# A change to a kernel

A Trainium2 kernel in Tile. Each change is traced through the code before it is run; then its result is given, and at the end why.

## The inputs

From the reference program:

~~~python
D_MODEL = 1024
BATCH = 1
SEQ = 256
DEPTH = 2
GRID_W = 64
CTX_LEN = 256
N_MIXERS = 2
CHUNK = 128
D_FF = 2816
FFN_RES = 0.5
NORM_EPS = 1e-6
N_MOD = 9
M_HEADS = 8
M_DK = D_MODEL // 16
M_DV = D_MODEL // M_HEADS
M_QK = M_HEADS * M_DK
M_V = M_HEADS * M_DV
CONV_W = 5
M_IN = 2 * M_QK + 2 * M_V + 4 * M_HEADS
M_INIT = -1e30
R_HEADS = 4
R_DK = D_MODEL // R_HEADS
R_DV = 2 * R_DK
R_QK = R_HEADS * R_DK
R_V = R_HEADS * R_DV
R_IN = 2 * R_QK + 2 * R_V
ROPE_BASE = 10000.0
N_A = (DEPTH + 1) // 2
N_B = DEPTH // 2
kernel_name = "hybrid_mlstm_retention_macaron_dit"
F32 = jnp.float32
_drawn_inputs = setup_inputs
def setup_inputs(seed: int = 0) -> dict:
    key = jax.random.key(seed)
    ks = jax.random.split(key, 20)
    nrm = lambda k, shape, s: jax.random.normal(k, shape, F32) * s
    x = nrm(ks[0], (BATCH, SEQ, D_MODEL), 1.0)
    c = nrm(ks[1], (BATCH, D_MODEL), 1.0)
    ctx = nrm(ks[2], (BATCH, CTX_LEN, D_MODEL), 1.0)
    c_ctx = nrm(ks[3], (D_MODEL,), 1.0)
    mod_w = nrm(ks[4], (DEPTH, D_MODEL, N_MOD * D_MODEL), 0.5 * D_MODEL ** -0.5)
    mod_b = nrm(ks[5], (DEPTH, N_MOD * D_MODEL), 0.01)
    norm_g = 1.0 + nrm(ks[6], (DEPTH, 3, D_MODEL), 0.01)
    ffn_w13 = nrm(ks[7], (DEPTH, 2, D_MODEL, 2 * D_FF), D_MODEL ** -0.5)
    ffn_w2 = nrm(ks[8], (DEPTH, 2, D_FF, D_MODEL), D_FF ** -0.5)
    m_w_in = nrm(ks[9], (N_A, D_MODEL, M_IN), D_MODEL ** -0.5)
    f_bias = jnp.linspace(3.0, 6.0, M_HEADS, dtype=F32)
    zero_h = jnp.zeros((M_HEADS,), F32)
    m_gate_b = jnp.concatenate([zero_h, f_bias, zero_h, f_bias]) + nrm(ks[10], (N_A, 4 * M_HEADS), 0.1)
    m_conv_w = nrm(ks[11], (N_A, CONV_W, 2 * M_QK), CONV_W ** -0.5)
    m_norm_g = 1.0 + nrm(ks[12], (N_A, M_V), 0.01)
    m_w_out = nrm(ks[13], (N_A, M_V, D_MODEL), M_V ** -0.5)
    r_w_in = nrm(ks[14], (N_B, D_MODEL, R_IN), D_MODEL ** -0.5)
    decay0 = jnp.log(jnp.exp2(5.0 + jnp.arange(R_HEADS, dtype=F32)) - 1.0)
    r_decay = decay0 + nrm(ks[15], (N_B, 2, R_HEADS), 0.05)
    r_norm_g = 1.0 + nrm(ks[16], (N_B, R_V), 0.01)
    r_w_out = nrm(ks[17], (N_B, R_V, D_MODEL), R_V ** -0.5)
    final_g = 1.0 + nrm(ks[18], (D_MODEL,), 0.01)
    return {"x": x, "c": c, "ctx": ctx, "c_ctx": c_ctx, "mod_w": mod_w, "mod_b": mod_b,
            "norm_g": norm_g, "ffn_w13": ffn_w13, "ffn_w2": ffn_w2, "m_w_in": m_w_in,
            "m_gate_b": m_gate_b, "m_conv_w": m_conv_w, "m_norm_g": m_norm_g, "m_w_out": m_w_out,
            "r_w_in": r_w_in, "r_decay": r_decay, "r_norm_g": r_norm_g, "r_w_out": r_w_out,
            "final_g": final_g}
def setup_inputs(seed=0):
    import zlib
    import numpy as np
    out = dict(_drawn_inputs(seed))
    spreads = {}
    factors = {'mod_b': 3.616, 'norm_g': 8.0, 'm_norm_g': 8.0, 'r_norm_g': 8.0, 'final_g': 5.807}
    for name, (base, spread) in spreads.items():
        noise = np.random.default_rng([zlib.crc32(name.encode()), seed]).standard_normal(out[name].shape)
        drawn = base * np.exp(spread * noise) if base else spread * noise
        out[name] = __import__('jax').numpy.asarray(drawn.astype(out[name].dtype))
    for name, factor in factors.items():
        out[name] = (out[name] * factor).astype(out[name].dtype)
    return out
~~~

## The kernel

This version passes the check below. Parts that the changes do not touch are left out, as marked.

~~~python
from contextlib import ExitStack
import numpy as np
import concourse.bacc as bacc
import concourse.bass as bass
import concourse.tile as tile
from concourse import mybir
from concourse.bass_utils import run_bass_kernel_spmd
F32 = mybir.dt.float32
F32R = mybir.dt.float32r
AF = mybir.ActivationFunctionType
ALU = mybir.AluOpType
AX = mybir.AxisListType
PSUM = bass.MemoryType.PSUM
DM = 1024
KT = 8
DFF = 2816
NT = 512
EPS = 1e-6
NEG = -1e30
def shape_consts():
    i = np.arange(128)
    s, t = i[:, None], i[None, :]
    ident = np.eye(128)
    up = (s <= t) * 1.0
    low = (s >= t) * 1.0
    c1 = np.concatenate([ident, up, low], 1).astype(np.float32)
# ... lines 27 to 38 left out
    A = {k: np.asarray(v) for k, v in inputs.items()}
# ... lines 40 to 71 left out
def build(nc, tc, dr, out):
    V, S, G, TE = nc.vector, nc.scalar, nc.gpsimd, nc.tensor
    es = ExitStack()
    def pool(name, bufs=1, st=es, **k):
        return st.enter_context(tc.tile_pool(name=name, bufs=bufs, **k))
    const = pool("const")
    raws = pool("raws", 3)
    wsp = pool("wsp", 4)
# ... lines 80 to 83 left out
    psA = pool("psA", 4, space=PSUM)
    psY = pool("psY", 4, space=PSUM)
    def bankA():
        return psA.tile([128, 512], F32, name="A", tag="A")
    def bankY():
        return psY.tile([128, 512], F32, name="Y", tag="Y")
    def t2k(dtype=F32, n=512):
        return tmp.tile([128, 520], dtype, name="t", tag="t")[:, :n]
    def in_order():
        return tc.manual_schedule(engines={mybir.EngineType.PE})
    def seg(s):
        return slice(s * 256, s * 256 + 256)
    V.memset(fill.tile([128, 24], F32, name="fill"), 0.0)
    V.memset(const.tile([128, 8], F32, name="fill0"), 0.0)
    ident = const.tile([128, 128], F32, name="ident")
    nc.gpsimd.dma_start(out=ident, in_=dr["c1"][:, 0:128])
    ones = const.tile([128, 128], F32, name="ones")
    V.memset(ones, 1.0)
    mhalf = const.tile([128, 16], F32, name="mhalf")
    V.memset(mhalf, -0.5)
    VT = const.tile([128, 72], F32, name="VT")
    sv = ExitStack()
    VB = pool("vb", 1, sv, side="right").tile([128, 192], F32, name="VB")
    XT = const.tile([128, KT, NT], F32, name="XT")
    xh = const.tile([128, KT, NT], F32R, name="xh")
    xl = const.tile([128, KT, NT], F32R, name="xl")
# ... lines 110 to 114 left out
    FG = VT[:, 64:72]
# ... lines 116 to 118 left out
    def split2(src, hi, lo):
        S.activation(out=hi, in_=src, func=AF.Copy)
        def low():
            return V.tensor_tensor(out=lo, in0=src, in1=hi.bitcast(F32), op=ALU.subtract)
        return U["low"].append(low) if "low" in U else low()
    def mm3(ps, l, r, first, last):
        TE.matmul(ps, l[0], r[0], start=first, stop=False)
        TE.matmul(ps, l[0], r[1], start=False, stop=False)
        return TE.matmul(ps, l[1], r[0], start=False, stop=last)
    def rstd_of(ms, n, scale):
# ... lines 129 to 135 stand in the diff
        keep = k in (0, 6, 7)
        sq = nrm.tile([128, 256], F32, name="nacc" if keep else "nsq", bufs=4 if keep else 2)
        S.activation(out=sq, in_=src, func=AF.Square)
        if keep:
            N.setdefault(s, []).append(sq)
        else:
            G.tensor_tensor(out=N[s][0], in0=N[s][0], in1=sq, op=ALU.add)
    def norm_rstd(N, s, ps):
        for t in range(2):
            for i, a in enumerate(N[s]):
                TE.matmul(ps[:, 256 + t:257 + t], a[:, t * 128:(t + 1) * 128], ones[:, 0:1],
                          start=(i == 0), stop=(i == len(N[s]) - 1))
        return rstd_of(ps[:, 256:258], 2, 1.0 / DM)
    def norm_bcast(r, ps):
        for t in range(2):
            TE.matmul(ps[:, t * 128:(t + 1) * 128], r[:, t:t + 1].to_broadcast([128, 128]), ident,
                      start=True, stop=True)
        return ps[:, 0:256]
    def norm_apply(s, l, j, bc, ks=range(KT)):
        for k in ks:
            x, h, lo = XT[:, k, seg(s)], xh[:, k, seg(s)], xl[:, k, seg(s)]
            t = t2k(n=256)
            g_, b_ = GP[l][:, s, j, k:k + 1], MD[l][:, s, 24 * j + k:24 * j + k + 1]
            if k % 2:
                V.tensor_tensor(out=t, in0=x, in1=bc, op=ALU.mult)
                u = t2k(n=256)
                S.activation(out=u, in_=t, func=AF.Identity, scale=g_, bias=b_)
                split2(u, h, lo)
            else:
                V.scalar_tensor_tensor(out=t, in0=x, scalar=g_, in1=bc, op0=ALU.mult, op1=ALU.mult)
                S.activation(out=h, in_=t, func=AF.Identity, bias=b_)
                V.scalar_tensor_tensor(out=lo, in0=t, scalar=b_, in1=h.bitcast(F32), op0=ALU.add, op1=ALU.subtract)
    def norm_seg(N, s, l, j, steps=False):
        ps = bankA() if s == 0 else bankY()
        r = []
        def sums():
            r.append(norm_rstd(N, s, ps))
        def rest():
            norm_apply(s, l, j, norm_bcast(r[0], ps))
        if steps:
# ... lines 176 to 181 stand in the diff
    def mods_finish(l, ns, ws):
        for n in ns[::2]:
            j, e = n // 6, n // 2 % 3
            for w in ws:
                m = MD[l][:, w, n * 4:n * 4 + 8]
                if e == 1:
                    V.scalar_tensor_tensor(out=GP[l][:, w, j], in0=m, scalar=1.0,
                                           in1=NG[:, (l * 3 + j) * 8:(l * 3 + j) * 8 + 8], op0=ALU.add, op1=ALU.mult)
                if e == 2:
                    V.tensor_scalar(out=GT[l][:, w, j], in0=m, scalar1=(1.0 if j == 1 else 0.5), scalar2=None,
                                    op0=ALU.mult)
    def mod_pieces(groups, mp):
        pieces = [(l, g, f) for l, g in groups for f in range(g[0] * 4, g[-1] * 4 + 4)]
        raw = {}
        def need(l, f):
            return (1,) if l == 1 and f >= 40 else (0, 1)
        def load(i):
            l, g, f = pieces[i]
            raw[i] = mp["r"].tile([128, DM], F32, name="mr", tag="mr")
            nc.sync.dma_start(out=raw[i], in_=dr["mod_t"][l, f * 128:(f + 1) * 128, :])
        def add(i):
# ... lines 203 to 206 left out
            for w in need(l, f):
                V.tensor_tensor_reduce(out=mp["j"], in0=raw[i], in1=mp["c"][:, w], scale=1.0,
# ... lines 209 to 213 left out
        def piece(i):
            def fn(W):
                with tc.issue_after(state["lo"].ins):
# ... lines 217 to 219 left out
    def spread(res, extra, marks):
        mixed, done = [], 0
        for i, r in enumerate(res):
            mixed.append(r)
# ... lines 224 to 230 left out
    def ffn(l, which, segs, groups, on_tile, on_seg, first="seg"):
# ... lines 232 to 236 left out
        P = {}
        res = []
# ... lines 239 to 241 left out
        def start(W):
            if groups:
                mp["r"] = pool("mr", 3, st)
                if first == "k":
                    mp["c"], mp["j"] = U["mc"], U["mj"]
                else:
                    mp["c"] = mc = pool("mc", 1, st).tile([128, 2, DM], F32, name="mc")
                    mp["j"] = pool("mj", 1, st).tile([128, DM], mybir.dt.bfloat16, name="mj")
                    nc.gpsimd.dma_start(out=mc.rearrange("p w k -> p (w k)"), in_=dr["cc"].to_broadcast([128, 2 * DM]))
                    for w in range(2):
                        S.activation(out=mc[:, w], in_=mc[:, w], func=AF.Silu)
            P["g"] = pool("g", 12, st)
            P["s"] = pool("s", 4, st)
        if first != "k":
            res.append((start, None, None))
        parts = ((0, 10), (10, 12))
        for d0, nd in parts:
            for p in range(d0, d0 + nd, 2):
                sv = {}
                for ab in range(2):
                    col = ab * DFF + p * 128
                    src = w13[:, col:col + 256].rearrange("(k p) c -> p k c", p=128)
                    def half(W, hf, p=p, ab=ab, sv=sv, cols=None, mid=True):
                        if hf == 0 and ("ps", ab) not in sv:
                            sv["ps", ab] = {m: bankY() if first == "k" and p == 2 and ab == 0 else bankA() for m in range(2)}
                        ps = sv["ps", ab]
# ... lines 268 to 271 left out
                        for k, m in order:
                            mm3(ps[m][:, b:e], [W(i, k)[:, m * 128:(m + 1) * 128] for i in range(2)],
                                (xh[:, k, b:e], xl[:, k, b:e]), k == 0, k == KT - 1)
                        if hf == 0 and mid:
                            W.mid()
                    def done(p=p, ab=ab, sv=sv):
                        ps = sv["ps", ab]
                        for m in range(2):
                            if ab == 0:
                                sv[m] = P["s"].tile([128, 512], F32, name="s", tag="s")
                                S.activation(out=sv[m][:, a:z], in_=ps[m][:, a:z], func=AF.Silu)
                            else:
                                g = P["s"].tile([128, 512], F32, name="s", tag="s")
                                V.tensor_tensor(out=g[:, a:z], in0=sv[m][:, a:z], in1=ps[m][:, a:z], op=ALU.mult)
# ... lines 286 to 292 left out
                        done()
                    def fn_seg(W, ab=ab, half=half, done=done, sv=sv):
                        sv["W", ab], sv["half", ab], sv["done", ab] = W, half, done
                        for hf in range(2):
                            half(W, hf, cols=(0, 256), mid=ab == 0)
                        if ab:
                            for x in range(2):
                                for hf in range(2):
                                    sv["half", x](sv["W", x], hf, cols=(256, 512), mid=False)
                                if x == 0:
                                    W.mid()
# ... lines 304 to 311 stand in the diff
                            res += [(start, None, None)] + late
                    else:
                        by_seg = p == 0 and first == "seg" and len(segs) > 1
                        res.append((fn_seg, src, "k2n" if ab else "kn") if by_seg else
                                   (fn, src, "kn" if p == 0 and first == "seg" else "k" + narrow))
            ku = [(k, min(4, d0 + nd - k)) for k in range(d0, d0 + nd, 4)]
            fin = d0 == parts[-1][0]
            for mg in range(2):
                Y = {}
                for k0, nk in ku:
# ... lines 322 to 325 left out
                    last = k0 == ku[-1][0]
                    stop = last or (pair and k0 == ku[-3][0])
# ... lines 328 to 342 left out
                    def fn(W, k0=k0, nk=nk, mg=mg, Y=Y, f=f, last=last, fin=fin, stop=stop):
                        if f:
                            Y.update({m: bankY() for m in range(4)})
                        def done(m):
                            for s in segs:
                                accum(mg * 4 + m, Y[m][:, seg(s)], GT[l][:, :, j], s)
                                if fin and last:
                                    on_tile(s, mg * 4 + m)
                        products(W, Y, a, z, k0, nk, f, stop, done, W)
                        if last and fin and mg == 1:
                            on_seg(segs[0])
                    def fn0(W, k0=k0, nk=nk, Y=Y):
                        Y.update({m: bankA() for m in range(4)})
                        Y["W"] = W, k0, nk
                        products(W, Y, 0, 256, k0, nk, True, False, None, W)
                    def fn1(W, k0=k0, nk=nk, Y=Y):
# ... lines 359 to 366 left out
                        Y.update({m: bankY() for m in range(4)})
                        with tc.issue_after(i.ins), in_order():
# ... lines 369 to 372 left out
                    if pair and k0 >= ku[-2][0]:
                        res.append((fn1, src, "k2n") if last else (fn0, src, "kn"))
                    else:
                        res.append((fn, src, "k" + narrow))
        n = len(res)
        if groups:
            ex = mod_pieces(groups, mp)
            own = len(groups[0][1]) * 4 if (l, 6 * j + 4) == (groups[0][0], groups[0][1][0]) else 0
            res = spread(res, ex, [(2, 0)] + [(11, own)] * (own > 0) + [(n - 5, len(ex))])
        res.append((lambda W: st.close(), None, None))
        if first == "k":
            res.append((lambda W: sm.close(), None, None))
        return res
    def logsig(dst, src, n):
        sp = t2k()
        z, w, q, m = [sp[:, i * n:(i + 1) * n] for i in range(4)]
        S.activation(out=z, in_=src, func=AF.Abs)
        S.activation(out=z, in_=z, func=AF.Exp, scale=-1.0)
        V.tensor_scalar(out=w, in0=z, scalar1=2.0, scalar2=None, op0=ALU.add)
        V.reciprocal(out=w, in_=w)
        V.tensor_tensor(out=w, in0=w, in1=z, op=ALU.mult)
        V.tensor_tensor(out=q, in0=w, in1=w, op=ALU.mult)
        V.tensor_scalar(out=z, in0=q, scalar1=1.0 / 15, scalar2=1.0 / 13, op0=ALU.mult, op1=ALU.add)
# ... lines 396 to 398 left out
        V.tensor_tensor(out=z, in0=z, in1=w, op=ALU.mult)
        V.tensor_scalar(out=m, in0=src, scalar1=0.0, scalar2=None, op0=ALU.min)
        V.scalar_tensor_tensor(out=dst, in0=z, scalar=-2.0, in1=m, op0=ALU.mult, op1=ALU.add)
# ... lines 402 to 410 left out
    def mlstm(on_tile, on_seg):
        win = dr["m_in"]
        st = ExitStack()
        res = []
        X = {}
        def start(W):
# ... lines 417 to 422 left out
            wg = t2k(n=256).rearrange("p (k c) -> p k c", k=KT)
            nc.gpsimd.dma_start(out=wg, in_=win[:, 3072:3104].rearrange("(k p) c -> p k c", p=128))
            qk = [p.tile([128, 2, 2, NT], F32, name=f"qk{h}", tag=f"qk{h}") for h in range(2)]
            X["q"], X["k"] = [z[:, 0] for z in qk], [z[:, 1] for z in qk]
# ... lines 427 to 431 left out
            wgh = X["p2"].tile([128, KT, 128], F32R, name="b4", tag="b4")
            wgl = X["p2"].tile([128, KT, 128], F32R, name="b4", tag="b4")
            G.memset(wgh.bitcast(F32), 0.0)
            G.memset(wgl.bitcast(F32), 0.0)
            split2(wg, wgh[:, :, 0:32], wgl[:, :, 0:32])
            X["wg"] = (wgh, wgl)
        res.append((start, None, None))
        def qk(u):
            src = win[:, u * 256:(u + 1) * 256].rearrange("(k p) c -> p k c", p=128)
            def products(W, pp, b, e, mid):
                for hf in range(2):
                    ks = range(hf * 4, hf * 4 + 4)
                    for k, m in ([(k, m) for k in ks for m in range(2)] if e - b == 256 else
                                 [(k, m) for m in range(2) for k in ks]):
                        mm3(pp[m][:, b:e], [W(i, k)[:, m * 128:(m + 1) * 128] for i in range(2)],
                            (xh[:, k, b:e], xl[:, k, b:e]), k == 0, k == KT - 1)
                    if hf == 0 and mid:
                        W.mid()
            def fn(W):
                pp = {m: bankA() for m in range(2)}
                if u == 0:
                    X["first"] = W, pp
                    products(W, pp, 0, 256, True)
                elif u == 2:
# ... lines 456 to 461 stand in the diff
                    conv(2, pp)
                else:
                    products(W, pp, 0, 512, True)
                    conv(u, pp)
            def conv(u, pp):
                for m in range(2):
                    c = u * 2 + m
                    pad = t2k(n=520).rearrange("p (s t) -> p s t", s=2)
                    G.memset(pad[:, :, 0:2], 0.0)
                    G.memset(pad[:, :, 258:260], 0.0)
                    S.activation(out=pad[:, :, 2:258], in_=pp[m].rearrange("p (s t) -> p s t", s=2), func=AF.Copy)
                    cv = t2k()
                    cs = cv.rearrange("p (s t) -> p s t", s=2)
                    V.tensor_scalar(out=cs, in0=pad[:, :, 0:256], scalar1=CW[:, c:c + 1], scalar2=None, op0=ALU.mult)
                    for w in range(1, 5):
                        V.scalar_tensor_tensor(out=cs, in0=pad[:, :, w:w + 256], scalar=CW[:, w * 8 + c:w * 8 + c + 1],
                                               in1=cs, op0=ALU.mult, op1=ALU.add)
                    S.activation(out=X["q" if c < 4 else "k"][c % 4 // 2][:, c % 2, :], in_=cv, func=AF.Silu)
            return (fn, src, "kn" if u == 0 else "k2n" if u == 2 else "k")
        def vo(u):
            Y = {}
            r = []
            for kh in range(2):
                src = win[kh * 512:(kh + 1) * 512, 1024 + u * 512:1024 + (u + 1) * 512].rearrange(
                    "(k p) c -> p k c", p=128)
                def fn(W, kh=kh):
                    if kh == 0:
                        for t in range(4):
                            Y[t] = bankY()
                        if u < 2:
                            if u:
                                X["v"][u] = X["p"].tile([128, 4, 4, 129], F32, name=f"v{u}")
                            G.memset(X["v"][u][:, :, :, 128:129], 1.0)
                        else:
                            X["so"][u - 2] = X["p"].tile([128, 4, 512], F32, name=f"so{u}")
                            ng = X["p"].tile([128, 512], F32, name="ng", tag="ng")
                            nc.gpsimd.dma_start(
                                out=ng, in_=dr["m_ng"][:, (u - 2) * 512:(u - 1) * 512].to_broadcast([128, 512]))
                            G.tensor_scalar(out=ng, in0=ng, scalar1=0.5, scalar2=None, op0=ALU.mult)
                            X["ng"] = ng
                    token_major(W, Y, range(4), kh)
                    for t in range(4):
                        if kh == 1:
                            if u < 2:
                                S.activation(out=X["v"][u][:, t, :, 0:128],
                                             in_=Y[t].rearrange("p (h e) -> p h e", h=4), func=AF.Copy)
                            else:
                                so = X["so"][u - 2][:, t, :]
                                S.activation(out=so, in_=Y[t], func=AF.Tanh, scale=0.5)
                                V.scalar_tensor_tensor(out=so, in0=so, scalar=1.0, in1=X["ng"],
                                                       op0=ALU.add, op1=ALU.mult)
                r.append((fn, src, "k"))
            return r
        def wout(hh, u):
# ... lines 516 to 539 left out
            def fn(W):
                products(W, {m: bankY() for m in range(4)}, u, 0, 512, done((0, 1)), W)
            def fn0(W):
                X["W"] = W
                products(W, {m: bankA() for m in range(4)}, 0, 0, 256, done((0,)), W)
            def fn1(W):
                W0 = X["W"]
                i = products(W, {m: bankA() for m in range(4)}, 1, 0, 256, done((0,)))
                norm = on_seg(0, True)
                with tc.issue_after(i.ins), in_order():
                    products(W0, {m: bankY() for m in range(4)}, 0, 256, 512, done((1,)), among=norm)
                    W.mid()
                    products(W, {m: bankY() for m in range(4)}, 1, 256, 512, done((1,)))
                on_seg(1)
# ... lines 554 to 560 stand in the diff
        res += v3[:1] + [part(intra, 0, 1)] + v3[1:] + [wout(0, 0), part(intra, 1, 1), wout(0, 1)]
        res += [part(fin, 0, 1), part(fin, 1, 1), wout(1, 0), wout(1, 1)]
        res.append((lambda W: st.close(), None, None))
        return res
    def gates(X):
        p = X["p"]
        ps = bankY()
        wgh, wgl = X["wg"]
        for k in range(KT):
            mm3(ps, (wgh[:, k, :], wgl[:, k, :]), (xh[:, k, :], xl[:, k, :]), k == 0, k == KT - 1)
        gr = t2k()
        S.activation(out=gr[:32], in_=ps[:32], func=AF.Identity, bias=X["gb"])
        gb = bankA()
        ps = gb[:, 0:128]
        for t in range(4):
            TE.transpose(ps[:, t * 32:(t + 1) * 32], gr[:32, t * 128:(t + 1) * 128], ident[:32, :32])
        pv = ps.rearrange("p (s c d g) -> p d s g c", s=2, c=2, d=2)
        gt = t2k(n=128)
# ... lines 579 to 585 left out
        ps = gb[:, 128:256]
        TE.matmul(ps[:, 0:32], X["up"], lf[:, 0:32], start=True, stop=True)
        TE.matmul(ps[:, 32:64], X["low"], lf[:, 32:64], start=True, stop=True)
        TE.matmul(ps[0:1, 64:128], ones[:, 0:1], lf, start=True, stop=True)
        b = p.tile([128, 64], F32, name="b")
        V.tensor_copy(out=b, in_=ps[:, 0:64])
        bl = p.tile([1, 64], F32, name="bl")
        V.tensor_copy(out=bl, in_=ps[0:1, 64:128])
        a = p.tile([128, 64], F32, name="a")
        V.tensor_tensor(out=a, in0=ig, in1=b, op=ALU.subtract)
        ps = gb[:, 256:448]
        TE.transpose(ps[:64, 0:128], a, ident)
        cmt = t2k()
        cm = [cmt[:64, 0:256], cmt[:64, 256:512]]
        G.memset(cmt[:64], -3e38)
        V.tensor_copy(out=cm[0][:, 64:192], in_=ps[:64, 0:128])
        al = p.tile([64, 1], F32, name="al")
        V.reduce_max(out=al, in_=cm[0][:, 64:192], axis=AX.X)
        TE.matmul(ps[0:1, 128:192], al, ident[:64, :64], start=True, stop=True)
        alr = p.tile([1, 64], F32, name="alr")
        V.tensor_copy(out=alr, in_=ps[0:1, 128:192])
# ... lines 607 to 625 left out
        ps = gb[:, 0:129]
        TE.matmul(ps[:, 0:128], ones[0:1, :], rows.rearrange("p a r -> p (a r)"), start=True, stop=True)
        TE.matmul(ps[:64, 128:129], rows[:, 0, :], ones[0:1, 0:1], start=True, stop=True)
        mm = p.tile([128, 128], F32, name="mm")
        V.tensor_copy(out=mm, in_=ps[:, 0:128])
        mpc = p.tile([64, 1], F32, name="mpc")
        V.tensor_copy(out=mpc, in_=ps[:64, 128:129])
        nw = t2k(n=256)[:64].rearrange("p (a t) -> p a t", a=2)
        nm = nw[:, 0]
        V.tensor_scalar(out=nm, in0=cmax, scalar1=mpc, scalar2=-1.0, op0=ALU.max, op1=ALU.mult)
        S.activation(out=nw[:, 1], in_=nm, func=AF.Exp, bias=mpc)
# ... lines 637 to 640 left out
        V.tensor_tensor(out=ws, in0=a, in1=mm[:, 64:128], op=ALU.subtract)
        S.activation(out=ws, in_=ws, func=AF.Exp)
        wp = p.tile([128, 64], F32, name="wp")
        V.tensor_tensor(out=wp, in0=mm[:, 0:64], in1=mm[:, 64:128], op=ALU.subtract)
        S.activation(out=wp, in_=wp, func=AF.Exp)
        ps = gb[:, 256:320]
        TE.transpose(ps[:, 0:64], nm, ident[:64, :64])
        em = p.tile([128, 64], F32, name="em")
        V.tensor_tensor(out=em, in0=ps[:, 0:64], in1=b, op=ALU.subtract)
        S.activation(out=em, in_=em, func=AF.Exp)
        X.update(a=a, nwd=nwd, ws=ws, wp=wp, em=em)
    def ktok(X, hh):
        kt = X["p"].tile([128, 4, 256], F32, name="kt", tag="kt")
        for tt in range(2):
            ps = bankA()
            for t in range(2):
                for m in range(2):
                    TE.transpose(ps[:, (t * 2 + m) * 128:(t * 2 + m + 1) * 128],
                                 X["k"][hh][:, m, (tt * 2 + t) * 128:(tt * 2 + t + 1) * 128], ident)
            S.activation(out=kt[:, tt * 2:tt * 2 + 2, :].rearrange("p t c -> p (t c)"), in_=ps, func=AF.Copy)
        X["kt"] = kt
    def states(X, hh):
        kt, v = X["kt"], X["v"][hh]
        for n in range(3):
            for d in range(2):
# ... lines 666 to 668 left out
                kw = t2k(n=256)
# ... lines 670 to 674 left out
                ps = bankA()[:, :258].rearrange("p (i e) -> p i e", i=2)
                for h in range(4):
                    o = (h % 2) * 64
                    TE.matmul(ps[o:o + 64, h // 2, :], kw[:, h * 64:(h + 1) * 64], v[:, t, h, :], start=True, stop=True)
# ... lines 679 to 688 left out
    def intra(X, s, hh):
        q, k, v = X["q"][hh], X["k"][hh], X["v"][hh]
        ti = [slice(s * 256 + c * 128, s * 256 + c * 128 + 128) for c in range(2)]
        sb = [bankA() for _ in range(2)]
        with in_order():
            for i in range(2):
                for c in range(2):
                    for g in range(2):
                        x, o = (i * 2 + c) * 128, g * 64
                        TE.matmul(sb[g][:, x:x + 128], k[o:o + 64, i, ti[c]], q[o:o + 64, i, ti[c]],
# ... lines 699 to 702 left out
        for d in range(2):
# ... lines 704 to 706 left out
            WI = t2k().rearrange("p (i t) -> p i t", i=2)
# ... lines 708 to 712 left out
            G.affine_select(out=E, in_=E, pattern=[[0, 8], [sg, 128]], base=0, channel_multiplier=-sg,
                            compare_op=ALU.is_ge, fill=NEG)
            for x in range(8):
                S.activation(out=E[:, x], in_=E[:, x], func=AF.Exp, bias=X["a"][:, r0 + x:r0 + x + 1])
# ... lines 717 to 722 left out
            for c in range(2):
                n = s * 2 + (c ^ d)
                hv = hs[:, c].rearrange("p (i g) e -> p g i e", g=2)
                pb = [bankA()[:, :258].rearrange("p (i e) -> p i e", i=2) for _ in range(2)]
                with in_order():
                    for g in range(2):
                        for i in range(2):
                            TE.matmul(pb[g][:, i, :], E[:, i * 4 + g * 2 + c], v[:, s * 2 + c, 2 * i + g, :],
                                      start=(i == 0 or n == 0), stop=(n == 0))
                    for i in range(2 * (n > 0)):
                        for g in range(2):
                            o = g * 64
                            TE.matmul(pb[g][:, i, :], WI[o:o + 64, i, c * 128:c * 128 + 128], X["C", d, n - 1][o:o + 64, i],
                                      start=False, stop=(i == 1))
                for g in range(2):
                    dn = small.tile([128, 2], F32, name="dn")
                    S.activation(out=dn, in_=pb[g][:, :, 128], func=AF.Abs)
# ... lines 740 to 742 left out
                    for i in range(2):
                        if d == 0:
                            S.activation(out=hg[:, i, :], in_=pb[g][:, i, 0:128], func=AF.Copy, scale=dn[:, i:i + 1])
# ... lines 746 to 748 left out
    def fin(X, s, hh):
# ... lines 750 to 759 left out
        r = rstd_of(mv[:, :, 1], 8, 1.0)
        nb = small.tile([128, 8], F32, name="nb")
        V.scalar_tensor_tensor(out=nb, in0=mv[:, :, 0], scalar=-1.0, in1=r, op0=ALU.mult, op1=ALU.mult)
        for h in range(8):
# ... lines 764 to 766 left out
            else:
                S.activation(out=hx[:, h, :], in_=hx[:, h, :], func=AF.Identity, scale=r[:, h:h + 1],
                             bias=nb[:, h:h + 1])
        for c in range(2):
            t = s * 2 + c
            hf = hs[:, c].rearrange("p h e -> p (h e)")
            G.tensor_tensor(out=hf, in0=hf, in1=X["so"][hh][:, t, :], op=ALU.mult)
            ps = bankA()
            for h in range(4):
                TE.transpose(ps[:, h * 128:(h + 1) * 128], hs[:, c, h, :], ident)
# ... lines 777 to 779 left out
    def retention(on_tile, on_seg):
        win = dr["r_in"]
        st = ExitStack()
        res = []
        X = {}
# ... lines 785 to 802 left out
        def rope(hl, pe, po):
# ... lines 804 to 808 left out
            G.tensor_tensor(out=dst[:, 0, :], in0=t[0], in1=t[1], op=ALU.subtract)
            t = [t2k(n=256) for _ in range(2)]
            V.tensor_tensor(out=t[0], in0=pe, in1=X["sin"], op=ALU.mult)
            V.tensor_tensor(out=t[1], in0=po, in1=X["cos"], op=ALU.mult)
            G.tensor_tensor(out=dst[:, 1, :], in0=t[0], in1=t[1], op=ALU.add)
            split2(dst, *hl)
        def proj_k(h):
            X[h] = H = {}
            def fn(W):
                H["k"] = pair("k", [128, 2, NT])
                pp = [bankA() for _ in range(2)]
                for b, z in ([(0, 256), (256, 512)] if h == 0 else [(0, 512)]):
                    for hf in range(2):
                        ks = range(hf * 4, hf * 4 + 4)
                        for k, e in ([(k, e) for k in ks for e in range(2)] if h == 0 else
                                     [(k, e) for e in range(2) for k in ks]):
                            mm3(pp[e][:, b:z], [W(i, k)[:, e, :] for i in range(2)],
                                (xh[:, k, b:z], xl[:, k, b:z]), k == 0, k == KT - 1)
# ... lines 827 to 833 left out
        def proj_q(h):
            H = X[h]
            def fn(W):
                H["q"] = [z[:, 16:528].rearrange("p (e t) -> p e t", e=2) for z in pair("q", [128, 576])]
                pp = [bankA() for _ in range(2)]
                for hf in range(2):
                    for e in range(2):
                        for k in range(hf * 4, hf * 4 + 4):
                            mm3(pp[e][:, 0:256], [W(i, k)[:, e, :] for i in range(2)],
                                (xh[:, k, 256:512], xl[:, k, 256:512]), k == 0, k == KT - 1)
# ... lines 844 to 847 left out
        def proj_vg(h, vg):
# ... lines 849 to 852 left out
            for kh in range(2):
                src = win[kh * 512:(kh + 1) * 512, c0 + h * 512:c0 + (h + 1) * 512].rearrange("(k p) c -> p k c", p=128)
                def fn(W, kh=kh):
                    if kh == 0:
# ... lines 857 to 860 left out
                            H["ng"] = X["p2"].tile([128, 512], F32, name="ng", tag="ng")
                            nc.gpsimd.dma_start(
                                out=H["ng"], in_=dr["r_ng"][:, h * 512:(h + 1) * 512].to_broadcast([128, 512]))
                        for t in tt:
                            Y[t] = bankY()
                    token_major(W, Y, tt, kh)
                    for t in tt:
                        if kh == 1:
                            if vg == 0:
                                split2(Y[t], *(z[:, t, :] for z in H["v"]))
                            else:
                                g = H["g"][:, t - 2, :]
                                S.activation(out=g, in_=Y[t], func=AF.Silu)
                                G.tensor_tensor(out=g, in0=g, in1=H["ng"], op=ALU.mult)
                r.append((fn, src, "k"))
            return r
        def decay(h):
            def fn(W):
                D = X["p"].tile([128, 4, 256], F32, name="D", tag="D")
                lg0, lg1 = X["lg"][:, h:h + 1], X["lg"][:, 4 + h:5 + h]
                for i in range(2):
                    t = t2k(n=256)
                    kw0 = dict(bias=X["nl"][:, h:h + 1]) if i else {}
                    kw1 = dict(bias=X["nl"][:, 4 + h:5 + h]) if i else {}
                    S.activation(out=D[:, i, :], in_=X["a0"], func=AF.Exp, scale=lg0, **kw0)
                    S.activation(out=t, in_=X["b0"], func=AF.Exp, scale=lg1, **kw1)
                    G.tensor_tensor(out=D[:, i, :], in0=D[:, i, :], in1=t, op=ALU.add)
                dx = D[:, 2:4, :].rearrange("p a t -> p (a t)")
                t = t2k()
                S.activation(out=dx, in_=X["pos"], func=AF.Exp, scale=lg0)
                S.activation(out=t, in_=X["neg"], func=AF.Exp, scale=lg1)
                G.tensor_tensor(out=dx, in0=dx, in1=t, op=ALU.mult)
                for i in range(2):
                    z = D[:, 2 + i, i * 128:(i + 1) * 128]
                    G.tensor_tensor(out=z, in0=z, in1=ident, op=ALU.add)
                X[h]["D"] = D
            return (fn, None, None)
        def scores(h):
            def fn(W):
# ... lines 900 to 902 left out
                for b in range(2):
                    ps = bankA()
                    with in_order():
# ... lines 906 to 910 left out
                    t = t2k()
# ... lines 912 to 916 left out
        def values(h):
            def fn(W):
                H = X[h]
                H["y"] = {}
                for t in range(2):
                    ps = bankY()
# ... lines 923 to 929 left out
                    r = rstd_of(mv[:, 1:2], 1, 1.0)
# ... lines 931 to 935 left out
        def turn(h):
            def fn(W):
# ... lines 938 to 940 left out
                for t in range(2):
                    ps = bankA()
                    for m in range(4):
                        X["last"] = TE.transpose(ps[:, m * 128:(m + 1) * 128], H["y"][t][:, m * 128:(m + 1) * 128], ident)
# ... lines 945 to 948 left out
        def outp(h):
            r = []
            for u in range(2):
                src = dr["r_out"][h * 512:(h + 1) * 512, u * 512:(u + 1) * 512].rearrange("(k p) c -> p k c", p=128)
                def fn(W, u=u):
                    yh, yl = X[h]["yT"]
                    ps = {m: bankA()[:, :256] for m in range(4)}
# ... lines 956 to 968 left out
                r.append((fn, src, "kn"))
            return r
        def behind(step):
            def fn(W):
                with tc.issue_after(X["last"].ins):
                    step[0](W)
            return (fn,) + step[1:]
        for h in range(4):
            res += [proj_k(h), decay(h), proj_q(h)]
            if h:
                res.append(turn(h - 1))
            v = proj_vg(h, 0)
            g = proj_vg(h, 1)
            res += [v[0], scores(h), v[1]]
            if h:
                o = outp(h - 1)
                res += (g + [values(h), o[0], turn(3), behind(o[1])]) if h == 3 else (o + g + [values(h)])
            else:
                res += g + [values(h)]
        res += outp(3)
        res.append((lambda W: st.close(), None, None))
        return res
    N0, N1, N2, N3, N4, N5, N6 = ({} for _ in range(7))
    s0, sm = ExitStack(), ExitStack()
    U = {}
    def mod_load(k):
        U["w", k] = w = U["pw"].tile([128, KT, 256], F32, name="w", tag="w")
        nc.sync.dma_start(out=w.rearrange("p c f -> p (c f)"), in_=dr["mod_s"][k])
    def first_load(n, h):
        src = steps[wsteps[n]][1]
        if h == 0:
            raw[n] = raws.tile([128, 2048], F32, name="raw", tag="raw")
        nc.sync.dma_start(out=raw[n][:, h * 1024:(h + 1) * 1024].rearrange("p (a b) -> p a b", a=4),
                          in_=src[:, h * 4:h * 4 + 4])
    def mod_sums(k):
        U["m", k] = ps = bankY()
        for c in range(KT):
            g = c % 4 * 32
            TE.matmul(ps[g:g + 32, 0:256], U["sc"][:, c], U["w", k][:, c], start=(c < 4), stop=(c >= 4))
        U["s", k] = sm_ = U["ps2"].tile([128, 256], F32, name="sm", tag="sm")
        S.activation(out=sm_, in_=ps[:, 0:256], func=AF.Copy)
    def mod_turn(k):
        ps = U["m", k]
        for e in range(2):
            TE.matmul(ps[:, 256 + 2 * e:258 + 2 * e], U["s", k][:, e * 128:(e + 1) * 128], CMB, start=True, stop=True)
        V.tensor_scalar(out=MD[0][:, :, k], in0=ps[:, 256:258], scalar1=MB[:, k:k + 1], scalar2=None, op0=ALU.add)
        V.tensor_scalar(out=GP[0][:, :, 0, k], in0=ps[:, 258:260], scalar1=U["mb1"][:, k:k + 1], scalar2=NG[:, k:k + 1],
                        op0=ALU.add, op1=ALU.mult)
    def normed(k, bc, between=None):
        t = t2k()
        for s in range(2):
            V.scalar_tensor_tensor(out=t[:, seg(s)], in0=XT[:, k, seg(s)], scalar=GP[0][:, s, 0, k:k + 1], in1=bc[:, seg(s)],
                                   op0=ALU.mult, op1=ALU.mult)
            U["hi", k] = S.activation(out=xh[:, k, seg(s)], in_=t[:, seg(s)], func=AF.Identity, bias=MD[0][:, s, k:k + 1])
        if between:
            between()
        for s in range(2):
            U["lo", k] = V.scalar_tensor_tensor(out=xl[:, k, seg(s)], in0=t[:, seg(s)], scalar=MD[0][:, s, k:k + 1],
# ... lines 1027 to 1032 stand in the diff
                          start=(k == 0 and i == 0 and x is xh), stop=(k == KT - 1 and x is xl))
    def first_stage():
        U["p"] = p = pool("st0", 1, s0)
        U["pw"] = pool("st1", 6, s0)
        U["ps2"] = pool("st2", 2, s0)
        pc = pool("sc", 1, sm, side="right")
        U["mc"] = mc = pc.tile([128, 2, DM], F32, name="mc")
        U["mj"] = pc.tile([128, DM], mybir.dt.bfloat16, name="mj")
        for k in range(0, KT, 2):
            nc.sync.dma_start(out=XT[:, k:k + 2, :], in_=dr["xt"][:, k:k + 2, :])
        nc.sync.dma_start(out=VT, in_=dr["vec"])
# ... lines 1044 to 1046 left out
        first_load(1, 0)
        for k in (1, 2, 3, 4):
            mod_load(k)
        first_load(0, 1)
        first_load(1, 1)
        for k in (5, 6, 7):
            mod_load(k)
        nc.sync.dma_start(out=mc.rearrange("p w k -> p (w k)"), in_=dr["cc"].to_broadcast([128, 2 * DM]))
        warm = p.tile([128, NT], F32R, name="warm")
        V.memset(warm.bitcast(F32), 1.0)
        U["sc"] = sc = p.tile([128, KT, 32], F32, name="scz")
# ... lines 1058 to 1066 stand in the diff
            S.activation(out=sq, in_=XT[:, k, :], func=AF.Square)
            if k:
                V.tensor_tensor(out=acc, in0=acc, in1=sq, op=ALU.add)
        S.activation(out=sc[:, :, 0:2], in_=VT[:, 0:16].rearrange("p (w k) -> p k w", w=2), func=AF.Silu)
        U["mb1"] = mb1 = p.tile([128, 8], F32, name="mb1")
        V.tensor_scalar(out=mb1, in0=MB[:, 8:16], scalar1=1.0, scalar2=None, op0=ALU.add)
        ps = bankY()
        for t in range(4):
            TE.matmul(ps[:, t:t + 1], acc[:, t * 128:(t + 1) * 128], ones[:, 0:1], start=True, stop=True)
        r = rstd_of(ps[:, 0:4], 4, 1.0 / DM)
        mod_sums(0)
        ps = bankY()
# ... lines 1079 to 1084 stand in the diff
        normed(0, ps, lambda: [f() for f in low])
        bc = p.tile([128, NT], F32, name="bc")
        S.activation(out=bc, in_=ps, func=AF.Copy)
        first_k(0, 0)
        split(1, 0)
        mod_sums(1)
        first_k(1, 0)
        mod_turn(1)
        normed(1, bc)
        mod_sums(2)
        mod_turn(2)
        for k in range(1, KT):
            if k + 1 < KT:
                normed(k + 1, bc)
            first_k(0, k)
            if k + 2 < KT:
                mod_sums(k + 2)
            if k == 2:
                split(0, 1)
                split(1, 1)
            first_k(1, k)
            if k + 2 < KT:
                mod_turn(k + 2)
# ... lines 1108 to 1139 stand in the diff
    f00 = ffn(0, 0, both, [(0, range(4, 6)), (0, range(6, 10)), (0, range(10, 16))], *into(N1, 0, 1), first="k")
    steps = f00[:2] + [(lambda W: s0.close(), None, None)]
    steps += f00[2:]
    steps += mlstm(*into(N2, 0, 2))
# ... lines 1144 to 1151 stand in the diff
    AHEAD = 3
    def load(n):
        _, src, mode = steps[wsteps[n]]
        a, b = src.shape[1], src.shape[2]
        r = raws.tile([128, 2048], F32, name="raw", tag="raw")
        nc.sync.dma_start(out=r[:, :a * b].rearrange("p (a b) -> p a b", a=a), in_=src)
        raw[n] = r
    def split(n, half):
        _, src, mode = steps[wsteps[n]]
        a, b = src.shape[1], src.shape[2]
# ... lines 1162 to 1165 left out
        hi = wsp.tile([128, 1088], F32R, name="wh", tag="wh")[:, o:o + na * b]
        lo = wsp.tile([128, 1088], F32R, name="wl", tag="wl")[:, o:o + na * b]
        src_ = raw[n][:, half * 1024:half * 1024 + na * b]
        if mode[:2] == "eo":
# ... lines 1170 to 1172 left out
            state["lo"] = split2(src_, hv, lv)
            halves[n, half] = (hv, lv)
        else:
            state["lo"] = split2(src_, hi, lo)
            halves[n, half] = tuple(z.rearrange("p (a b) -> p a b", a=na) for z in (hi, lo))
    todo = []
    for n in range(len(wsteps)):
        if steps[wsteps[n]][2] != "raw":
            todo += [(n, 0), (n, 1)]
    state = {"loaded": 0, "split": 0}
    def split_to(h):
        while state["split"] < len(todo) and 2 * todo[state["split"]][0] + todo[state["split"]][1] < h:
            if todo[state["split"]][0] >= state["loaded"]:
                break
            split(*todo[state["split"]])
            state["split"] += 1
# ... lines 1189 to 1195 left out
    for i, (fn, src, mode) in enumerate(steps):
# ... lines 1197 to 1200 left out
        if mode == "own":
            state["loaded"] = n + 1
            fn(Unit(n, src))
            continue
        while state["loaded"] < len(wsteps) and state["loaded"] < n + (AHEAD + 1 if n > 1 else 1):
            load(state["loaded"])
            state["loaded"] += 1
        with ExitStack() as late:
            if n == 2:
                for z in ("hi", "lo"):
                    late.enter_context(tc.issue_after(U[z, 7].ins))
# ... lines 1212 to 1214 left out
~~~

## The check

Each version is built for the chip and then run in the instruction-level simulator with its race detector on. The run must end, and the outputs must be finite and agree with the reference within bounds. A version can fail by a data race, a semaphore race, a deadlock, NaN or inf, wrong values, a read of memory that it has not written, or a refusal by the build. The simulator fills memory that was never written with NaN and refuses most reads of bytes that still belong to an earlier tile. Tile gives a tile its slot at its first write; tiles of one tag take their slots in the order in which the code first writes them, while other ready work may be reordered; a deadlock over slots is found when the kernel is built.

## Change 1, to the kernel above

~~~diff
--- before.py
+++ after.py
@@ -129,7 +129,7 @@
         a = small.tile([128, 16], F32, name="rsa")[:, :n]
         V.tensor_scalar(out=a, in0=ms, scalar1=scale, scalar2=EPS, op0=ALU.mult, op1=ALU.add)
         b = small.tile([128, 16], F32, name="rsb")[:, :n]
-        G.tensor_tensor(out=b, in0=a, in1=mhalf[:, :n], op=ALU.pow)
+        state["pow"] = G.tensor_tensor(out=b, in0=a, in1=mhalf[:, :n], op=ALU.pow)
         return b
     def norm_tile(N, s, k):
         src = XT[:, k, seg(s)]
@@ -176,6 +176,17 @@
             return {4: sums, 9: rest}
         sums()
         rest()
+    def norm_alone(N, s, l, j):
+        ps, spare = bankY(), bankY()
+        def keep_busy(n):
+            for _ in range(n):
+                TE.matmul(spare[:, :128], ident, ident, start=True, stop=True)
+        with in_order():
+            r = norm_rstd(N, s, ps)
+            keep_busy(4)
+            bc = norm_bcast(r, ps)
+            keep_busy(5)
+        norm_apply(s, l, j, bc)
     def accum(k, ps, gate, s):
         V.scalar_tensor_tensor(out=XT[:, k, seg(s)], in0=ps, scalar=gate[:, s, k:k + 1], in1=XT[:, k, seg(s)],
                                op0=ALU.mult, op1=ALU.add)
@@ -304,8 +315,7 @@
                                 sv["done", x]()
                     if first == "k" and p == 0:
                         def fn0(W, ab=ab, sv=sv):
-                            sv["ps", ab] = U["ps", ab] = {m: bankA() for m in range(2)}
-                            first_products[ab](W)
+                            first_products[ab](W, sv)
                         res.append((fn0, src, "own"))
                         late.append((lambda W, done=done: done(), None, None))
                         if ab:
@@ -456,6 +466,7 @@
                     W0, pp0 = X["first"]
                     products(W, pp, 0, 256, False)
                     products(W0, pp0, 256, 512, False)
+                    gates(X)
                     W.mid()
                     conv(0, pp0)
                     products(W, pp, 256, 512, False)
@@ -554,7 +565,7 @@
             return ((fn, src, "k") if hh == 0 else (fn0, src, "kn") if u == 0 else (fn1, src, "k2n"))
         def part(f, *a):
             return (lambda W: f(X, *a), None, None)
-        res += [qk(0), qk(2), part(gates)] + vo(0) + [qk(1), qk(3)]
+        res += [qk(0), qk(2)] + vo(0) + [qk(1), qk(3)]
         v1, v2, v3 = vo(1), vo(2), vo(3)
         res += [part(ktok, 0), part(states, 0), part(intra, 0, 0)] + v1 + [part(intra, 1, 0)]
         res += v2[:1] + [part(ktok, 1)] + v2[1:] + [part(states, 1), part(fin, 0, 0), part(fin, 1, 0)]
@@ -1027,6 +1038,8 @@
                                                 in1=xh[:, k, seg(s)].bitcast(F32), op0=ALU.add, op1=ALU.subtract)
     def first_k(ab, k):
         W = U["W", ab]
+        if k == 0:
+            U["sv", ab]["ps", ab] = U["ps", ab] = {m: bankA() for m in range(2)}
         for i, x in ((0, xh), (1, xh), (0, xl)):
             for m in range(2):
                 TE.matmul(U["ps", ab][m], W(i, k)[:, m * 128:(m + 1) * 128], x[:, k, :],
@@ -1058,9 +1071,11 @@
         V.memset(sc, 0.0)
         G.tensor_tensor(out=small.tile([128, 16], F32, name="rsb")[:, :4], in0=ones[:, :4], in1=mhalf[:, :4], op=ALU.pow)
         S.activation(out=small.tile([128, 16], F32, name="rsa")[:, :1], in_=ones[:, :1], func=AF.Silu)
-        idle = bankY()
-        for _ in range(34):
-            TE.matmul(idle, warm[:, :128], warm, start=True, stop=True)
+        idle = bankA()
+        def keep_busy(n):
+            for _ in range(n):
+                TE.matmul(idle, warm[:, :128], warm, start=True, stop=True)
+        keep_busy(29)
         acc = p.tile([128, NT], F32, name="acc")
         for k in range(KT):
             sq = t2k() if k else acc
@@ -1079,6 +1094,7 @@
         for t in range(4):
             TE.matmul(ps[:, t * 128:(t + 1) * 128], r[:, t:t + 1].to_broadcast([128, 128]), ident, start=True, stop=True)
         mod_turn(0)
+        keep_busy(7)
         U["low"] = low = []
         split(0, 0)
         del U["low"]
@@ -1108,32 +1124,50 @@
         for w in range(2):
             S.activation(out=mc[:, w], in_=mc[:, w], func=AF.Silu)
         state["split"] = 4
-    def first_a(W):
-        U["W", 0] = W
-    def first_b(W):
-        U["W", 1] = W
+    def first_a(W, sv):
+        U["W", 0], U["sv", 0] = W, sv
+    def first_b(W, sv):
+        U["W", 1], U["sv", 1] = W, sv
         E = mybir.EngineType
         with tc.manual_schedule(engines={E.PE, E.Activation, E.DVE, E.Pool, E.SP}):
             first_stage()
     first_products = (first_a, first_b)
-    def tail_tile(s, k):
-        norm_tile(N6, s, k)
-        y = t2k(n=256)
-        V.tensor_scalar(out=y, in0=XT[:, k, 256:512], scalar1=FG[:, k:k + 1], scalar2=None, op0=ALU.mult)
+    def tail_room(W):
+        U["fd"] = pool("fd", 1).tile([128, KT, 128], F32, name="fd")
+    def tail_diag(W):
+        with tc.issue_after(state["pow"].ins):
+            for k in range(KT):
+                G.tensor_scalar(out=U["fd"][:, k, :], in0=ident, scalar1=FG[:, k:k + 1], scalar2=None, op0=ALU.mult)
+    def tail_turn(k):
         for t in range(2):
             if k % 4 == 0:
                 U["o", t, k // 4] = bankA()
-            TE.transpose(U["o", t, k // 4][:, (k % 4) * 128:(k % 4 + 1) * 128], y[:, t * 128:(t + 1) * 128], ident)
+            TE.matmul(U["o", t, k // 4][:, (k % 4) * 128:(k % 4 + 1) * 128], XT[:, k, 256 + t * 128:384 + t * 128],
+                      U["fd"][:, k, :], start=True, stop=True)
+    def tail_tile(s, k):
+        norm_tile(N6, s, k)
+        if k < KT - 2:
+            tail_turn(k)
     def tail_seg(s):
-        r = norm_rstd(N6, 1, bankY())
+        ms = [bankY()[:, 0:1] for _ in range(2)]
+        with in_order():
+            tail_turn(KT - 2)
+            for i, a in ((1, 1), (0, 0), (2, 2)):
+                for t in range(2):
+                    TE.matmul(ms[t], N6[1][a][:, t * 128:(t + 1) * 128], ones[:, 0:1], start=(i == 1), stop=(i == 2))
+            tail_turn(KT - 1)
+        r = []
+        for t in range(2):
+            r.append(rstd_of(ms[t], 1, 1.0 / DM))
         for t in range(2):
             o = tmp.tile([128, 520], F32, name="t", tag="t")[:, :512], tmp.tile([128, 520], F32, name="t", tag="t")[:, :512]
             for h in range(2):
                 if h:
-                    V.tensor_scalar(out=o[h], in0=U["o", t, h], scalar1=r[:, t:t + 1], scalar2=None, op0=ALU.mult)
+                    V.tensor_scalar(out=o[h], in0=U["o", t, h], scalar1=r[t], scalar2=None, op0=ALU.mult)
                 else:
-                    S.activation(out=o[h], in_=U["o", t, h], func=AF.Copy, scale=r[:, t:t + 1])
-                nc.sync.dma_start(out=out[t * 128:(t + 1) * 128, h * 512:(h + 1) * 512], in_=o[h])
+                    S.activation(out=o[h], in_=U["o", t, h], func=AF.Copy, scale=r[t])
+                (nc.sync if h else nc.scalar).dma_start(
+                    out=out[t * 128:(t + 1) * 128, h * 512:(h + 1) * 512], in_=o[h])
     def into(N, l, j):
         return (lambda s, k: norm_tile(N, s, k)), (lambda s, steps=False: norm_seg(N, s, l, j, steps))
     both = (0, 1)
@@ -1144,8 +1178,10 @@
     steps += ffn(0, 1, both, [(0, range(16, 18)), (1, range(0, 4)), (1, range(6, 10))], *into(N3, 1, 0))
     steps += ffn(1, 0, both, [(1, range(4, 6)), (1, range(10, 18))], *into(N4, 1, 1))
     steps.append((lambda W: sv.close(), None, None))
-    steps += retention(*into(N5, 1, 2))
-    steps += ffn(1, 1, (1,), [], tail_tile, tail_seg)
+    steps += retention(into(N5, 1, 2)[0], lambda s: norm_alone(N5, s, 1, 2))
+    steps += [(tail_room, None, None)]
+    last = ffn(1, 1, (1,), [], tail_tile, tail_seg)
+    steps += last[:4] + [(tail_diag, None, None)] + last[4:]
     wsteps = [i for i, s_ in enumerate(steps) if s_[1] is not None]
     wi = {i: n for n, i in enumerate(wsteps)}
     raw, halves = {}, {}
~~~

### Trace

1. The diff, hunk by hunk.
 - `rstd_of` stores the Pool `pow` in `state["pow"]`.
 - `norm_alone` is new: two psY banks, `ident` filler matmuls, PE in manual order.
 - `fn0` passes `sv` on instead of making two A tiles.
 - `gates(X)` is called inside `qk(2)`, between `products(W0, pp0, 256, 512, False)` and `W.mid()`. The step `part(gates)` goes.
 - `first_k` makes the A tiles at k == 0.
 - `idle` moves from psY to psA, with 29 matmuls and later 7.
 - `first_a`/`first_b` store `sv`.
 - The tail gets `fd` [128, 8, 128] F32, matmuls by a diagonal instead of transposes, split `ms` banks, and output DMAs on two queues.
 - Retention now calls `norm_alone`; steps `tail_room` and `tail_diag` are added.

2. Is `state` bound when `rstd_of` first runs? `first_stage` runs from `fn0` inside the step loop, and `state = {"loaded": 0, "split": 0}` is executed before that loop. It is bound.

3. `norm_alone`: `norm_rstd` forms columns 256 and 257 of `ps` one after the other. Group t=1 sets `start` only after group t=0 has stopped. PSUM `first_mm` clears written-bits and not data, as the Trainium skill's PSUM page states, so column 256 survives. `norm_bcast` depends on `r`, which is computed after the read of `ps[:, 256:258]`. The four filler matmuls write `spare`, a different bank, each with start=True, and nobody reads it. Two of four Y slots are used. The retention call of `on_seg` stands in left-out lines, so its arguments cannot be checked.

4. `first_k` and `idle`: A-tagged first writes in `first_stage` are idle, (ab 0, m 0), (ab 0, m 1), (ab 1, m 0), (ab 1, m 1). That is five tiles over four slots. The fifth takes idle's slot. Idle's last access is in `keep_busy(7)`, traced before `first_k(0, 0)`, and it is PE work already behind in PE's order. It can be released. `done` reads `sv["ps", ab]`; `U["sv", ab]` is the same per-p dict, filled at k == 0, and both `done` steps come in `late`, after `first_b`. `warm` is set to 1.0 before any filler. This place holds.

5. `gates(X)` in `qk(2)`: which A slots are occupied at that point?
 - `qk(0)`: `pp = {m: bankA() for m in range(2)}`, saved in `X["first"]`. Two slots, written over columns 0:256.
 - `qk(2)`: two more A tiles, written by `products(W, pp, 0, 256, False)`.
 - psA is `pool("psA", 4, space=PSUM)`. All four slots are held.
 - Pending accesses: `pp0` is read only by `conv(0, pp0)`, traced after `gates`. `pp` is still to be written by `products(W, pp, 256, 512, False)` and read by `conv(2, pp)`.

6. `gates` makes `ps = bankY()`, then `gr = t2k()`, then `gb = bankA()`. The gb transposes `TE.transpose(ps[:, t * 32:(t + 1) * 32], ...)` are its first write and need a fifth A slot. Either `pp0[0]` or `pp0[1]` must be released by `S.activation(out=pad[:, :, 2:258], in_=pp[m]...)` in `conv(0, pp0)`.

7. Can `conv(0, pp0)` run before gb's write? No `in_order()` encloses this code, so engine order alone does not forbid it. ScalarE and Pool may take conv work first. The first question therefore closes for engine order, but the destination of that read has to be examined too.

8. `pad = t2k(n=520)...` is a tile of tag `t`, and so are `gr`, `gt`, `cmt` and `nw` in `gates`. Tiles of one tag are first written in the order of the code. In that order: gr, gt, cmt, ..., nw, and only then conv's pad and cv. What does nw's first write need? `V.tensor_scalar(out=nm, in0=cmax, scalar1=mpc, ...)`, with `nm = nw[:, 0]`. `mpc` comes from `V.tensor_copy(out=mpc, in_=ps[:64, 128:129])`, with `ps = gb[:, 0:129]`. So nw cannot be first written before gb has a slot and has been written. `gt` very likely waits in the same way through `pv`, though its writes are left out; nw suffices.

9. The cycle is then:
 - gb's first write waits for a psA slot.
 - A psA slot comes only from the ACT copy of `pp0` into `pad`. The other pair `pp` is released only by `conv(2, pp)`, whose pad is later still in tag `t`.
 - `pad`'s first write, `G.memset(pad[:, :, 0:2], 0.0)`, waits for nw's first write.
 - nw's first write waits for gb.
 The number of `tmp` slots, which is left out, does not matter: the order of first writes alone closes the cycle. In the earlier order, `part(gates)` ran after `conv(0, pp0)` and `conv(2, pp)` had been traced, so the pads stood before gates' `t` tiles and the banks could drain.

10. Could other work free a bank? Earlier A tiles are no help, since `pp0` and `pp` already hold every slot once written, and gb is the next A tile. If `pp[1]` were not yet written when gb asked, gb still could not overtake it, because A's first writes keep code order too. No schedule escapes.

11. Tail: `tail_turn` computes XTᵀ · diag(FG), with `XT` [128, 128] as lhsT and `fd[:, k, :]` as rhs, giving the [128 tokens, 128] block in PSUM. Both operands are F32 in SBUF. `fd` is filled by `tail_diag` after the fourth step of the last ffn, before any `on_tile`, and Pool touches only SBUF here. `FG` is in `VT` in `const`. The four `o` tiles take the four A slots at k = 0 and k = 4; by then the w13 products' A tiles have been read.

12. `ms`: the order of `a` is 1, 0, 2, with start at i == 1 and stop at i == 2, so each column sums all three. The two columns lie in separate Y banks, so their interleaved groups do not clear each other's bits. The banks for m 0 and 1 are freed by their `accum` reads. The final `rstd_of` uses [128, 1], which suits `scale=r[t]`. The DMA from `nc.scalar` is an HWDGE queue and the two destinations are disjoint.

13. Weighing: the other hunks close on the printed lines. The slot cycle between tag `A` and tag `t` in `qk(2)` is met on every schedule and would be found while the kernel is being built, before any value could be wrong. The forecast is a deadlock.

Verdict before the run: it deadlocks (chance of passing: 10 in 100).

### Result

The version deadlocked.

~~~text
DeadlockException: Deadlock detected!
Tile ng_4617 (needed by I-4618, InstDMACopy from kernel.py::509) is waiting for a slot of tag 'ng' (without tag= or offset=, a tile's tag is its name) of pool 'mx' (bufs=1); all of that tag's slots are held by ng_4308.
Tile A_3301 (needed by I-3302, InstMatmult from kernel.py::587) is waiting for a slot of tag 'A' (without tag= or offset=, a tile's tag is its name) of pool 'psA' (bufs=4); all of that tag's slots are held by A_3120, A_3121, A_3176, A_3177.
Tile wh_3716 (needed by I-3718, InstActivation from kernel.py::120) is waiting for a slot of tag 'wh' (without tag= or offset=, a tile's tag is its name) of pool 'wsp' (bufs=4); all of that tag's slots are held by wh_3572, wh_3600, wh_3634, wh_3664.
Tile raw_4019 (needed by I-4020, InstDMACopy from kernel.py::1193) is waiting for a slot of tag 'raw' (without tag= or offset=, a tile's tag is its name) of pool 'raws' (bufs=3); all of that tag's slots are held by raw_3570, raw_3632, raw_3714.
If the tiles on a line above must be live at the same time, raise bufs= for their tag or give some of them another tag.
  line 68, in kernel: with tile.TileContext(nc, schedule_with_timeline_sim=True) as tc:
~~~

## Trying a fix

Steps 5 to 9 found it: `A_3301` is `gb`; `A_3120`, `A_3121`, `A_3176` and `A_3177` are the four banks of `pp0` and `pp`. The `ng`, `wh` and `raw` lines are likely followers. One repair is to give `gb` a bank that `conv` need not free.

~~~diff
--- before.py
+++ after.py
@@ -582,5 +582,5 @@
         gr = t2k()
         S.activation(out=gr[:32], in_=ps[:32], func=AF.Identity, bias=X["gb"])
-        gb = bankA()
+        gb = bankY()
         ps = gb[:, 0:128]
         for t in range(4):
~~~

With `gb` in psY, `gates` uses two of four Y slots and needs no copy out of `pp0` or `pp`. Its tiles of tag `t` can be written and released, then `pad` follows and the A banks drain. `vo(0)` takes four Y slots, so it waits for `gates`, which needs nothing from `vo(0)`. The risk is a left-out line of `gates` or a later fault in the tail that this deadlock hid; both look less likely than a pass. Chance of passing: 86 in 100.

The patched version passed the check.

The run confirms that the build now finds an order and the values agree; the patched version was not run on a chip. It cures the fault, and `gates(X)` stays inside `qk(2)`. In return `gb` holds a Y slot until `em` is formed near the end of `gates`. No line of the message names tag `t`: its part in the cycle is read from the code and the check's rule on first writes, and the patch bears out that `gb` lacked a bank of psA. "so it waits for `gates`" is too wide: the `Y` tiles of `vo(0)` come behind `gb`'s first write in tag `Y`, and only those that lack a slot wait for `gates` to release one. By the code, tracing `conv(0, pp0)` before `gates(X)` would also open this cycle.

## Why change 1 failed

By the check's stated rule, tiles of one tag are first written in code order. A tile that a copy writes can therefore wait for data held back by the very bank that the copy would free, although no engine order forbids the copy.

Before the change `part(gates)` was a step of its own after `qk(2)`. Both `conv` calls, with their tiles of tag `t`, were traced ahead of `gates`.

On a chip. The build stops while the instructions are being ordered, so no program exists and nothing reaches a chip.

The trace in hindsight. The forecast was right. Step 8 decided it by finding that `pad` comes behind `nw` in tag `t`, after step 7 kept looking although engine order alone did not forbid the early copy.

Step 3 miscounts the fillers: `keep_busy(4)` and `keep_busy(5)` make nine matmuls into `spare`, not four. The slip does not touch the deadlock, since `spare` is one bank that nobody reads.

Step 3 left the caller of `norm_alone` open, so step 13 overstates when it says that the other hunks close on the printed lines. The patched version keeps `norm_alone`, the `first_k` tiles, `idle` in psA and the tail. It passed with all of them in place, though no run tested one of them alone.

To carry over. When a block that takes a PSUM tile is moved ahead of the evacuation of tiles filling that pool, check whether the evacuation's destination shares a tag with the block's temporaries, and whether one of these needs data from the block's PSUM tile. Code order of first writes in that tag can close a cycle even when no engine order does.
